# A change to a kernel

A Trainium2 kernel in raw Bass. Each change is traced through the code before it is run; then its result is given, and at the end why.

## The inputs

From the reference program:

~~~python
D_MODEL = 1024
BATCH = 1
SEQ = 256
DEPTH = 2
N_MIXERS = 2
N_SB_LAYERS = (DEPTH + 1) // 2
N_MLA_LAYERS = DEPTH // 2
Q_BLOCK = 128
EPS = 1e-6
SB_HEADS = 16
SB_HEAD_DIM = D_MODEL // SB_HEADS
MLA_HEADS = 16
MLA_Q_LORA = 256
MLA_KV_LORA = 128
MLA_NOPE_DIM = 64
MLA_ROPE_DIM = 32
MLA_V_DIM = 64
ROPE_THETA = 10000.0
D_FF = 2816
FFN_RESIDUAL_WEIGHT = 0.5
N_NORMS_PER_LAYER = 6
N_A_LAYERS = DEPTH // 2
N_B_LAYERS = DEPTH - N_A_LAYERS
M_HEADS = 4
M_DV = D_MODEL // M_HEADS
M_DK = M_DV // 2
M_CHUNK = 64
GATE_CAP = 15.0
M_QK_W = M_HEADS * M_DK
M_V_W = M_HEADS * M_DV
M_IN_COLS = 2 * M_QK_W + 2 * M_V_W + 2 * M_HEADS
M_SPLITS = [M_QK_W, 2 * M_QK_W, 2 * M_QK_W + M_V_W, 2 * M_QK_W + 2 * M_V_W, 2 * M_QK_W + 2 * M_V_W + M_HEADS]
A_HEAD_DIM = 64
A_Q_HEADS = D_MODEL // A_HEAD_DIM
A_KV_HEADS = 4
A_GROUP = A_Q_HEADS // A_KV_HEADS
WINDOW = 128
ROPE_DIM = A_HEAD_DIM // 4
ROPE_THETA_2 = 500000.0
D_FF_2 = 4 * D_MODEL
PLE_DIM = 256
LN_EPS = 1e-5
def setup_inputs(seed=0):
    out = dict(first_inputs(seed))
    for name, value in second_inputs(seed + 1).items():
        if name != "x":
            out[name + "_2"] = value
    return out
def setup_inputs(seed=0):
    import zlib
    import numpy as np
    out = dict(_drawn_inputs(seed))
    spreads = {}
    factors = {'a_b_igate_2': 64.0,
     'a_head_norm_g_2': 36.907,
     'kv_b_2': 8.0,
     'b_b_q_2': 50.167,
     'b_sinks_2': 8.0,
     'b_b_o_2': 4.262,
     'ple_b_gate_2': 8.0}
    for name, (base, spread) in spreads.items():
        noise = np.random.default_rng([zlib.crc32(name.encode()), seed]).standard_normal(out[name].shape)
        drawn = base * np.exp(spread * noise) if base else spread * noise
        out[name] = __import__('jax').numpy.asarray(drawn.astype(out[name].dtype))
    for name, factor in factors.items():
        out[name] = (out[name] * factor).astype(out[name].dtype)
    return out
~~~

## The kernel

This version passes the check below. Parts that the changes do not touch are left out, as marked.

~~~python
from contextlib import ExitStack
import numpy as np
import concourse.bass as bass
from concourse import mybir
F32 = mybir.dt.float32
F32R = mybir.dt.float32r
I32 = mybir.dt.int32
ALU = mybir.AluOpType
ACT = mybir.ActivationFunctionType
AX = mybir.AxisListType
P = 128
S = 256
T = S // P
D = 1024
KD = D // P
BANK = 512
RAW = 2
RING = 4
UNIT = 2048
# ... lines 20 to 26 left out
HEADS = 16
HD = 64
PAIRS = HEADS // 2
QB = 3 * P
NG = 12 * KD + 3
Q_LORA, KV_LORA, ROPE, NOPE = 256, 128, 32, 64
MLA_IN = Q_LORA + KV_LORA + ROPE
MLA_W = NOPE + ROPE
# ... lines 35 to 37 left out
M_HEADS = 4
M_DK = 128
# ... lines 40 to 52 left out
        self.eng, self.sem, self.n = eng, sem, 0
    def link(self, ins):
        self.n += 1
        ins.then_inc(self.sem, 1)
        self.eng.wait_ge(self.sem, self.n)
    def count(self, ins):
        self.n += 1
        ins.then_inc(self.sem, 1)
def inverse_frequencies(theta, width):
    return (np.float32(theta) ** (-(np.arange(0, width, 2, dtype=np.float32) / np.float32(width)))).astype(np.float32)
def build(nc, a, out):
    ctx = ExitStack()
    with ctx:
        def sb(name, shape, dt=F32):
            return ctx.enter_context(nc.sbuf_tensor(name, shape, dt))
        def sem(name):
            return ctx.enter_context(nc.semaphore(name))
        x = sb("x_rows", [P, T, D])
        xn = sb("scratch_rows", [P, T, D])
        xTh = sb("turned_high", [P, KD, S], F32R)
        xTl = sb("turned_low", [P, KD, S], F32R)
        raw = sb("weights_raw", [P, RAW, UNIT])
        whi = sb("weights_high", [P, RING, UNIT], F32R)
        wlo = sb("weights_low", [P, RING, UNIT], F32R)
# ... lines 77 to 81 left out
        gain_cols = sb("gain_columns", [P, NG])
        ident = sb("identity", [P, P])
        scales = sb("rms_scales", [P, T, P])
        eps = sb("eps", [P, 3])
        stat = sb("stat", [P, 64])
        work = sb("work", [P, 13312])
# ... lines 88 to 105 left out
        acc = ctx.enter_context(nc.psum_tensor("acc", [P, T, D], F32))
        wk = ctx.enter_context(nc.psum_tensor("wk", [P, 4, BANK], F32))
        landed = [sem(f"unit_landed_{s}") for s in range(RAW)]
        high_ready = sem("unit_high_ready")
        unit_ready = sem("unit_ready")
        unit_done = sem("unit_done")
# ... lines 112 to 136 left out
        act_chain = sem("act_chain")
# ... lines 138 to 145 left out
        trig_ready = sem("trig_ready")
# ... lines 147 to 168 left out
        def row_vectors(name, n):
            return {"ffn": lambda: [g[n // 2, 1 + 4 * (n % 2)]], "sb": lambda: [g[0, 3]], "mla": lambda: [g[1, 3]],
                    "mlstm": lambda: [a["a_head_norm_g_2"][0], a["mix_ln_g_2"][0], a["mix_ln_b_2"][0]],
                    "swa": lambda: [a["kv_b_2"], a["b_b_q_2"][0], a["b_b_o_2"][0], a["mix_ln_g_2"][1], a["mix_ln_b_2"][1]],
                    "mlp": lambda: [a["mlp_ln_g_2"][n], a["mlp_ln_b_2"][n]], "ple": lambda: [a["ple_b_gate_2"][n]]}[name]()
        VECTORS = [(v, s, j) for s, name in enumerate(STAGES)
                   for j, v in enumerate(row_vectors(name, STAGES[:s].count(name)))]
        plan, at = [], 0
        for n, name in enumerate(STAGES):
            plan.append((name, at, STAGES[:n].count(name)))
            at += STAGE_UNITS[name]
# ... lines 180 to 185 stand in the diff
            return U + (r if r < 2 else 2 * r - 2)
        def mlp_down_unit(U, r):
            return U + min(2 * r + 3, r + MG)
        sb_q = work[:, 0:2048].rearrange("p (j s) -> p j s", s=S)
        sb_k = work[:, 2048:4096].rearrange("p (j s) -> p j s", s=S)
        sb_v = work[:, 4096:6144].rearrange("p (t d) -> p t d", t=T)
        sb_a = work[:, 6144:6144 + 3 * QB].rearrange("p (b n) -> p b n", b=3)
        mla_q = work[:, 0:3072].rearrange("p (t h w) -> p t h w", t=T, h=HEADS)
        mla_qT = work[0:MLA_W, 3072:7168].rearrange("p (h s) -> p h s", s=S)
        mla_kT = work[0:MLA_W, 7168:11264].rearrange("p (h s) -> p h s", s=S)
# ... lines 196 to 220 left out
        sin1 = trig[:, 0:32].rearrange("p (t n) -> p t n", t=T)
        sin2 = trig[:, 32:48].rearrange("p (t n) -> p t n", t=T)
        cos1 = trig[:, 48:80].rearrange("p (t n) -> p t n", t=T)
        cos2 = trig[:, 80:96].rearrange("p (t n) -> p t n", t=T)
        NMAX, SUMS, RECIP, SINKX, SMALL = range(5)
# ... lines 226 to 232 stand in the diff
        ple_rows = work[:, 12800:13312].rearrange("p (t n) -> p t n", t=T)
        def rope(E, order, rows, sin, cos, n, at, tiles=range(T)):
            heads = rows.shape[2]
            shape = [P, T, heads, n]
            size = T * heads * n
            prods = [work[:, at + j * size:at + (j + 1) * size]
                     .rearrange("p (t h n) -> p t h n", t=T, h=heads) for j in range(4)]
            x1, x2 = rows[:, :, :, 0:n], rows[:, :, :, n:2 * n]
            for t in tiles:
                c = cos[:, t, :].unsqueeze(1).broadcast_to([P, heads, n])
                s_ = sin[:, t, :].unsqueeze(1).broadcast_to([P, heads, n])
                for dst, src, by in ((0, x1, c), (1, x2, s_), (2, x2, c), (3, x1, s_)):
                    last = E.tensor_tensor(prods[dst][:, t], src[:, t], by, ALU.mult)
                    if not (t == tiles[-1] and dst == 3):
                        order.count(last)
            order.link(last)
            for t in tiles:
                last = E.tensor_tensor(x1[:, t], prods[0][:, t], prods[1][:, t], ALU.subtract)
                order.count(last)
                last = E.tensor_tensor(x2[:, t], prods[2][:, t], prods[3][:, t], ALU.add)
                if t < tiles[-1]:
                    order.count(last)
            return last
# ... lines 256 to 258 left out
        def _(sp):
# ... lines 260 to 338 left out
        def _(pool):
# ... lines 340 to 343 left out
            nc.gpsimd.affine_select(out=ident[:, :], in_=ident[:, :], compare_op=ALU.not_equal, fill=1.0,
                                    base=0, pattern=[[-1, P]], channel_multiplier=1).then_inc(ident_ready, 1)
# ... lines 346 to 349 left out
            nc.gpsimd.affine_select(out=neg_tri[:, :], in_=neg_tri[:, :], compare_op=ALU.is_ge, fill=0.0,
                                    base=0, pattern=[[-1, P]], channel_multiplier=1).then_inc(masks_ready, 1)
            nc.gpsimd.affine_select(out=later[:, :], in_=later[:, :], compare_op=ALU.is_gt, fill=0.0,
                                    base=0, pattern=[[1, P]], channel_multiplier=-1).then_inc(masks_ready, 1)
            for col, theta, width in ((0, 10000.0, ROPE), (16, 500000.0, ROPE2)):
                for j, f in enumerate(inverse_frequencies(theta, width)):
                    ins = nc.gpsimd.memset(inv_freq[:, col + j:col + j + 1], float(f))
                    ins.then_inc(freq_ready, 1)
            for bias in (causal, window):
                nc.gpsimd.memset(bias[:, :], 0.0).then_inc(pool_chain, 1)
            pool.wait_ge(pool_chain, 6)
            for bias in (causal, window):
                d = diagonal(bias[:, :])
                nc.gpsimd.affine_select(out=d, in_=d, compare_op=ALU.is_ge, fill=MASKED, base=0,
                                        pattern=[[0, 2], [-1, P]], channel_multiplier=1).then_inc(bias_ready, 1)
            nc.gpsimd.affine_select(out=window[:, P:S], in_=window[:, P:S], compare_op=ALU.is_gt, fill=MASKED, base=0,
                                    pattern=[[1, P]], channel_multiplier=-1).then_inc(bias_ready, 1)
            for j, b in enumerate(("a_b_igate_2", "a_b_fgate_2")):
                pool.dma_start(gate_bias[:, j * M_HEADS:(j + 1) * M_HEADS],
                               a[b][0].partition_broadcast(P)).then_inc(ml["bias_loaded"], 16)
            pool.dma_start(sinks[:, :], a["b_sinks_2"][0].partition_broadcast(P)).then_inc(sinks_loaded, 16)
# ... lines 371 to 381 stand in the diff
                                          ).then_inc(mla_s["k_copied"], 1)
            def mlstm_stage(s, nv):
                if s:
                    pool.wait_ge(x_ready, T * s)
                order.count(nc.gpsimd.memset(ml_bound, 0.0))
                order.link(nc.gpsimd.memset(ml_select, 0.0))
                d = diagonal(ml_bound)
                nc.gpsimd.affine_select(out=d, in_=d, compare_op=ALU.is_ge, fill=MASKED, base=0,
                                        pattern=[[0, 2], [1, P]], channel_multiplier=-1).then_inc(ml["consts"], 1)
                sel = ml_select.rearrange("p (h n) -> p h n", n=P)
                nc.gpsimd.affine_select(out=sel, in_=sel, compare_op=ALU.not_equal, fill=-1.0, base=0,
                                        pattern=[[-1, M_HEADS], [0, P]], channel_multiplier=1).then_inc(ml["consts"], 1)
                pool.wait_ge(vec_loaded[nv % 3], 16 * (nv // 3 + 1))
                for t in range(T):
                    pool.wait_ge(ml["o_kept"], t + 1)
                    nc.gpsimd.tensor_tensor(ml_gate[:, t, :], ml_gate[:, t, :], vec[:, nv % 3, :],
                                            ALU.mult).then_inc(ml["gated"], 1)
            def swa_stage():
                pool.wait_ge(trig_ready, 1)
                pool.wait_ge(swa_s["rows_kept_v"], 1)
                k = swa_kv[:, :, 0:KV_HEADS * HD].rearrange("p t (h w) -> p t h w", w=HD)
                rope(nc.gpsimd, order, k[:, :, :, 0:ROPE2], sin2, cos2, ROPE2 // 2, 8192).then_inc(swa_s["roped"], 1)
                pool.wait_ge(swa_s["roped"], 1)
                pool.wait_ge(swa_s["rows_kept_v"], 2)
                rope(nc.gpsimd, order, swa_q[:, :, :, 0:ROPE2], sin2, cos2, ROPE2 // 2, 8192, [0]).then_inc(swa_s["roped"], 1)
            def vectors(upto):
                while sent[0] < min(upto, len(VECTORS)):
                    n = sent[0]
                    if n >= 3:
                        _, s, j = VECTORS[n - 3]
# ... lines 412 to 425 left out
            order = Chain(pool, pool_order)
# ... lines 427 to 440 left out
        def _(pe):
            def wait_unit(u):
                pe.wait_ge(unit_ready, u + 1)
            def product(dst, left, right, first, last):
                (lh, ll), (rh, rl) = left, right
                nc.tensor.matmul(dst, lh, rh, start=first, stop=False)
                nc.tensor.matmul(dst, lh, rl, start=False, stop=False)
                return nc.tensor.matmul(dst, ll, rh, start=False, stop=last)
# ... lines 449 to 538 left out
            def row_tile(u, dst, k0, t, n):
                wh, wl = slot(whi, u, 4), slot(wlo, u, 4)
                r = slice(t * P, (t + 1) * P)
                for k in range(4):
                    wait_turned(k0 + k, t)
                    mm = product(dst, (xTh[:, k0 + k, r], xTl[:, k0 + k, r]), (wh[:, k, 0:n], wl[:, k, 0:n]),
                                 k0 + k == 0, k0 + k == KD - 1)
                return mm
            def row_product(U, dst, halves=2, n=BANK, last=False, turn_second=None):
                for c in range(halves):
                    u = U + 2 * c
                    if c == 0 and turn_second is not None:
                        open_rows(u, lambda j, t: row_tile(u + j, dst(t, 0), 4 * j, t, n), turn_second)
                    elif last and c == halves - 1:
                        for t in range(T):
                            for h in range(2):
                                if t == 0:
                                    wait_unit(u + h)
                                mm = row_tile(u + h, dst(t, c), 4 * h, t, n)
                                if t == T - 1:
                                    mm.then_inc(unit_done, 1)
                            if t == 0:
                                mm.then_inc(result, 1)
                    else:
                        for h in range(2):
                            wait_unit(u + h)
                            for t in range(T):
                                mm = row_tile(u + h, dst(t, c), 4 * h, t, n)
                            mm.then_inc(unit_done, 1)
# ... lines 568 to 647 left out
            def attention(sm, qT, kT, v):
# ... lines 649 to 673 left out
                for h in range(HEADS):
                    if h + 2 < HEADS:
                        scores(h + 2)
                    turn_probs(h)
                    if h:
                        values(h - 1)
                values(HEADS - 1)
            def fill_free(sm, f):
                if f >= 4:
# ... lines 683 to 708 stand in the diff
                for j in range(PAIRS):
                    f = 2 + j
# ... lines 711 to 719 stand in the diff
                    for c in range(2):
                        h = slice(8 * c, 8 * c + 8)
                        mm = product(acc[:, t, c * BANK:(c + 1) * BANK], (xTh[:, 2, r], xTl[:, 2, r]),
# ... lines 723 to 729 stand in the diff
                pe.wait_ge(mla_s["v_kept"], 1)
                attention(mla_s, mla_qT, lambda h: mla_kT[:, h, :], lambda h, t: mla_v[:, t, h * HD:(h + 1) * HD])
            def turn_heads(sm, f0, rows, heads, width, shift=0):
                for j in range(heads // 2):
                    f = f0 + j
                    fill_free(sm, f)
                    for e in range(2):
                        for t in range(T):
                            mm = nc.tensor.transpose(wk[0:width, (f + shift) % 4, e * S + t * P:e * S + (t + 1) * P],
                                                     rows[:, t, 2 * j + e, :], ident[:, :])
                    mm.then_inc(sm["fill_ready"], 1)
            def mlstm_stage(U, turn_second):
# ... lines 742 to 744 left out
                wh, wl = slot(whi, u, 8), slot(wlo, u, 8)
# ... lines 746 to 750 left out
                mm.then_inc(unit_done, 1)
# ... lines 752 to 816 left out
            def ple_stage(U, n, turn_second):
# ... lines 818 to 821 left out
                for t in range(T):
# ... lines 823 to 825 left out
                    for k in range(2):
                        for c in range(2):
                            q = slice(c * BANK, (c + 1) * BANK)
                            dst = acc[:, 0, q] if t else wk[:, c, :]
# ... lines 830 to 839 left out
            for s, (name, U, n) in enumerate(plan):
                scaled = name in ("ffn", "sb", "mla")
                def turn_rows(t, m=m, s=s, rows=rows, scaled=scaled):
                    turn(m, x, lambda t: (scales_ready, T * rows + t + 1) if scaled else (x_ready, T * s - 1 + t), t, scaled)
                def turn_second(turn_rows=turn_rows):
                    turn_rows(1)
# ... lines 846 to 852 left out
                m, rows = m + 1, rows + scaled
# ... lines 854 to 869 left out
                if name in ("mla", "mlstm", "swa"):
                    turn_mixed(outs)
                    outs += 1
                    row_product(U + STAGE_UNITS[name] - 4, lambda t, c: acc[:, t, c * BANK:(c + 1) * BANK], last=True)
        @block.scalar
        def _(act):
            chain = Chain(act, act_chain)
            A = nc.scalar.activation
            next_unit, sums = [0], [0]
            def split(u):
# ... lines 880 to 886 stand in the diff
                    next_unit[0] += 1
            def root_mean_square(src, t, at, half=False):
                sums[0] += 1
                A(xn[:, t, :], src, ACT.Square, accum_out=stat[:, at:at + 1]).then_inc(squared, 1)
                act.wait_ge(squared, sums[0])
                A(stat[:, at + 2:at + 3], stat[:, at:at + 1], ACT.Sqrt, scale=(4.0 if half else 1.0) / D,
                  bias=eps[:, 1:2] if half else eps[:, 0:1]).then_inc(std_ready, 1)
            def keep_turned(m, gain, t):
                r = slice(t * P, (t + 1) * P)
                for b in range(KD // 2):
                    act.wait_ge(turned, KD * m + 4 * t + b + 1)
                    if gain is None:
                        A(xTh[:, 2 * b:2 * b + 2, r], wk[:, b, t * S:(t + 1) * S].rearrange("p (k s) -> p k s", k=2),
                          ACT.Copy).then_inc(turned_high, 1)
                    else:
                        for k in (2 * b, 2 * b + 1):
                            ins = A(xTh[:, k, r], wk[:, b, t * S + (k % 2) * P:t * S + (k % 2 + 1) * P], ACT.Copy,
                                    scale=gain[:, k:k + 1])
                        ins.then_inc(turned_high, 1)
            def keep_mixed(o):
                for b in range(KD // 2):
                    act.wait_ge(mix_turned, KD // 2 * o + b + 1)
                    A(xTh[:, 2 * b:2 * b + 2, :].rearrange("p k s -> p (k s)"), wk[:, b, :], ACT.Copy).then_inc(mix_high, 1)
            def enter_first(m, gain):
# ... lines 911 to 914 left out
                for t in range(T):
                    split_to(t + 1)
                    keep_turned(m, gain, t)
                    split_to(t + 2)
            def leave_rms(s, half, U, m, gain, scaled):
                act.preload_act_table_set("sqrt_and_others")
                act.wait_ge(result, s)
                root_mean_square(acc[:, 0, :], 0, 0, half)
                if scaled:
                    act.wait_ge(x_ready, T * s - 1)
# ... lines 925 to 934 stand in the diff
                    root_mean_square(x[:, 1, :], 1, 5)
                keep_turned(m, gain, 1)
            def leave_norm(norms, U, m):
                act.preload_act_table_set("sqrt_and_others")
                for t in range(T):
                    act.wait_ge(var_ready, T * norms + t + 1)
                    A(stat[:, 2 + t:3 + t], stat[:, 11 + 2 * t:12 + 2 * t], ACT.Sqrt,
                      bias=eps[:, 2:3]).then_inc(dev_ready, 1)
# ... lines 943 to 946 left out
            def leave_ple(n, U, m):
                act.preload_act_table_set("sigmoid_and_others")
                split_to(U + 2)
                for t in range(T):
                    act.wait_ge(ple_s["biased"], T * n + t + 1)
                    A(xn[:, t, :], xn[:, t, :], ACT.Sigmoid).then_inc(ple_s["gate"], 1)
# ... lines 953 to 956 left out
            def hidden_step(h, back, bank, buffer, func, unit, splits, last):
                act.wait_ge(unit_done, unit + 1)
# ... lines 959 to 1023 left out
            def pair_high(j):
                act.wait_ge(sbs["out_ready"], 2 * j + 2)
                A(xTh[:, j, :], acc[:, j % 2, 0:S], ACT.Copy).then_inc(sbs["out_high"], 1)
            def keep_fills(sm, fills, first, dst, width, shift=0):
                for f in fills:
                    if f % 2 == 0:
                        act.wait_ge(sm["fill_ready"], f - first + 1)
                        j = f - fills[0]
                        A(dst[0:width, 2 * j:2 * j + 2, :], wk[0:width, (f + shift) % 4, :].rearrange(
                            "p (e s) -> p e s", e=2), ACT.Copy).then_inc(sm["fill_a"], 1)
            def attention(sm, sink):
                def keep_probs(h):
# ... lines 1036 to 1038 left out
                    A(probs_T[:, h % 2, :], wk[:, 2 + h % 2, 0:QB], ACT.Copy).then_inc(sm["probs_kept"], 1)
                act.preload_act_table_set("natural_log_exp_and_others")
                for h in range(HEADS):
                    act.wait_ge(sm["max_ready"], h + 1)
                    for t, c in ((0, slice(0, P)), (1, slice(P, QB))):
                        e, at = hid[:, h % 3, c], 2 * h + t
                        ins = A(e, e, ACT.Exp, bias=att_stat[:, NMAX, at:at + 1], accum_out=att_stat[:, SUMS, at:at + 1])
                    ins.then_inc(sm["probs_ready"], 1)
                    if h:
                        keep_probs(h - 1)
                    if sink and h in (8, HEADS - 1):
                        c = slice(0, HEADS) if h == 8 else slice(HEADS, 2 * HEADS)
                        act.wait_ge(sm["sum_read"], (h + 1) // 8)
# ... lines 1052 to 1078 stand in the diff
                act.wait_ge(unit_done, U + 4)
                for t in range(T):
                    A(ml_gate[:, t, :], acc[:, t, :], ACT.Sigmoid).then_inc(ml["o_kept"], 1)
                split_to(U + 9)
                act.wait_ge(ml["biased"], 1)
                A(ml_small[:, 0:16], ml_small[:, 0:16], ACT.Tanh, scale=1.0 / GATE_CAP).then_inc(ml["tanh"], 1)
# ... lines 1085 to 1087 left out
                A(ml_small[:, 16:24], ml_small[:, 16:24], ACT.Ln, bias=1.0).then_inc(ml["log"], 1)
                split_to(U + 11)
                act.wait_ge(ml["m_ready"], 1)
                A(ML_FLOOR, ML_FLOOR, ACT.Exp, scale=-1.0).then_inc(ml["floor_ready"], 1)
                split_to(U + 13)
                for h in range(M_HEADS):
                    act.wait_ge(ml["bounded"], h + 1)
                    A(ml_decay[:, h, :], ml_decay[:, h, :], ACT.Exp).then_inc(ml["decay_ready"], 1)
                split_to(U + 14)
                for j in range(2):
                    act.wait_ge(unit_done, U + 10 + j)
                    A(ml_q[:, 2 * j:2 * j + 2, :].rearrange("p h s -> p (h s)"), wk[:, 1 + j, :], ACT.Copy,
                      scale=M_DK ** -0.5).then_inc(ml["q_kept"], 1)
# ... lines 1101 to 1113 left out
            for s, (name, U, n) in enumerate(plan + [(None, TOTAL, 0)]):
                scaled = name in ("ffn", "sb", "mla")
                gain = None
                if scaled:
                    col = {"ffn": (6 * (n // 2) + 4 * (n % 2)), "sb": 2, "mla": 8}[name] * KD
                    gain = gain_cols[:, col:col + KD]
# ... lines 1120 to 1149 left out
                if name in ("mla", "mlstm", "swa"):
                    keep_mixed(outs)
                    outs += 1
                    split_to(U + STAGE_UNITS[name] + 2)
        @block.vector
        def _(dve):
            chain = Chain(dve, dve_chain)
            V = nc.vector
# ... lines 1158 to 1165 stand in the diff
                    next_unit[0] += 1
            def keep_turned(m, gain, t):
                r = slice(t * P, (t + 1) * P)
                for b in range(KD // 2):
                    dve.wait_ge(turned_high, KD * m + 4 * t + b + 1)
                    if gain is None:
                        V.tensor_tensor(xTl[:, 2 * b:2 * b + 2, r], wk[:, b, t * S:(t + 1) * S].rearrange("p (k s) -> p k s", k=2),
                                        xTh[:, 2 * b:2 * b + 2, r].bitcast(F32), ALU.subtract).then_inc(turned_kept, 1)
                    else:
                        for k in (2 * b, 2 * b + 1):
                            ins = V.scalar_tensor_tensor(xTl[:, k, r], wk[:, b, t * S + (k % 2) * P:t * S + (k % 2 + 1) * P],
                                                         gain[:, k:k + 1], xTh[:, k, r].bitcast(F32),
                                                         ALU.mult, ALU.subtract)
                        ins.then_inc(turned_kept, 1)
            def keep_mixed(o):
                for b in range(KD // 2):
                    dve.wait_ge(mix_high, KD // 2 * o + b + 1)
                    V.tensor_tensor(xTl[:, 2 * b:2 * b + 2, :].rearrange("p k s -> p (k s)"), wk[:, b, :],
                                    xTh[:, 2 * b:2 * b + 2, :].rearrange("p k s -> p (k s)").bitcast(F32),
                                    ALU.subtract).then_inc(mix_kept, 1)
# ... lines 1186 to 1189 left out
            def scale_rows(t):
# ... lines 1191 to 1193 left out
                V.tensor_scalar(scales[:, t, :], ident[:, :], y, None, ALU.mult).then_inc(scales_ready, 1)
            def wait_result(s, U, t):
                if t == 0:
                    dve.wait_ge(result, s)
                else:
                    dve.wait_ge(unit_done, U)
            def enter_first(m, gain):
                for t in range(T):
                    scale_rows(t)
                for t in range(T):
# ... lines 1204 to 1210 stand in the diff
                    dve.wait_ge(squared, stds[0] + 1)
                    chain.count(V.tensor_tensor(xn[:, t, :], acc[:, t, :], vec[:, nv % 3, :], ALU.mult))
                def add(t):
                    V.scalar_tensor_tensor(x[:, t, :], xn[:, t, :], stat[:, 8 + t:9 + t], x[:, t, :],
                                           ALU.mult, ALU.add).then_inc(x_ready, 1)
                def inverse(t):
                    wait_std()
                    chain.link(V.reciprocal(stat[:, 8 + t:9 + t], stat[:, 2 + t:3 + t]))
                weighted(0)
                inverse(0)
                add(0)
                if scaled:
# ... lines 1223 to 1237 stand in the diff
                dve.wait_ge(act_ready, h + 1)
                e = hid[:, buffer, :]
                V.tensor_tensor(e, e, wk[:, bank, :], ALU.mult).then_inc(hidden_made, 1)
                if len(splits) == 3:
                    split(splits[1])
                dve.wait_ge(hidden_high, h + 1)
                V.tensor_tensor(hTl[:, buffer].rearrange("p k s -> p (k s)"), e,
                                hTh[:, buffer].rearrange("p k s -> p (k s)").bitcast(F32),
                                ALU.subtract).then_inc(hidden_ready, 1)
                for u in splits[2 if len(splits) == 3 else 1:]:
                    split(u)
            def open_hidden(U, H, r):
                split(U + 3)
                dve.wait_ge(unit_done, U + 2)
                if r == 1:
                    dve.wait_ge(act_ready, H + 1)
                    e = hid[:, 0, :].rearrange("p (t n) -> p t n", t=T)
                    V.tensor_tensor(e, e, acc[:, :, GW:2 * GW], ALU.mult).then_inc(hidden_made, 1)
                else:
                    for t in range(T):
                        dve.wait_ge(act_ready, H + t + 1)
                        V.tensor_tensor(hid[:, t, :], hid[:, t, :], acc[:, t, 0:BANK], ALU.mult).then_inc(hidden_made, 1)
# ... lines 1260 to 1266 left out
            def ffn(U, H):
                open_hidden(U, H, 1)
                for r in range(1, FG):
                    gate, up, _ = ffn_units(U, r)
# ... lines 1271 to 1281 left out
            def sb_stage(U):
                for j in range(12):
                    if j == 3:
                        dve.wait_ge(unit_done, U + 4)
                        for t in range(T):
                            ins = V.tensor_copy(sb_v[:, t, :], acc[:, t, :])
# ... lines 1288 to 1318 left out
            def keep_fills(sm, fills, first, dst, width, shift=0):
                for f in fills:
                    if f % 2:
                        dve.wait_ge(sm["fill_ready"], f - first + 1)
                        j = f - fills[0]
                        V.tensor_copy(dst[0:width, 2 * j:2 * j + 2, :], wk[0:width, (f + shift) % 4, :].rearrange(
                            "p (e s) -> p e s", e=2)).then_inc(sm["fill_v"], 1)
            def attention(sm, scale, bias, sink, mixed_before):
                def maxima(h):
# ... lines 1328 to 1333 left out
                    ins = V.tensor_reduce(both[:, 0:1], e[:, 0:P], AX.X, ALU.max, negate=True)
                    if sink:
                        chain.count(ins)
                    ins = V.tensor_reduce(both[:, 1:2], e[:, P:QB], AX.X, ALU.max, negate=True)
                    if sink:
                        chain.link(ins)
                        ins = V.tensor_scalar(both, both, minus_sinks[:, h:h + 1], None, ALU.min)
# ... lines 1341 to 1348 left out
                def outputs(c):
# ... lines 1350 to 1356 left out
                    for t in range(T):
                        ins = V.tensor_tensor(xn[:, t, c * BANK:(c + 1) * BANK].rearrange("p (h w) -> p h w", w=HD),
                                              acc[:, t, c * BANK:(c + 1) * BANK].rearrange("p (h w) -> p h w", w=HD),
                                              r[:, :, t:t + 1].broadcast_to([P, 8, HD]), ALU.mult)
                        if c:
                            ins.then_inc(mixed, 1)
                for h in range(HEADS):
                    maxima(h)
                    if h in (7, 15) and sink:
                        sink_terms(h // 8)
                    if h == 11:
# ... lines 1368 to 1407 stand in the diff
                split_to(U + 9)
                dve.wait_ge(ml["bias_loaded"], 32)
                dve.wait_ge(unit_done, U + 5)
                V.tensor_tensor(ml_pre, wk[:, 0, 0:16].rearrange("p (t n) -> p t n", t=T),
                                gate_bias[:, :].unsqueeze(1).broadcast_to([P, T, 8]), ALU.add).then_inc(ml["biased"], 1)
                dve.wait_ge(ml["tanh"], 1)
                chain.link(V.tensor_scalar(ml_small[:, 0:16], ml_small[:, 0:16], GATE_CAP, None, ALU.mult))
                forget = ml_pre[:, :, M_HEADS:8]
# ... lines 1416 to 1418 left out
                V.scalar_tensor_tensor(forget, forget, 0.0, ml_log, ALU.min, ALU.subtract).then_inc(ml["gates_ready"], 1)
# ... lines 1420 to 1439 left out
                for t in range(T):
                    ins = V.tensor_copy(ml_v[:, t, :], acc[:, t, :])
# ... lines 1442 to 1498 left out
                V.tensor_tensor(work[:, 0:D], acc[:, 0, :], vec[:, nv % 3, :], ALU.add).then_inc(swa_s["rows_kept_v"], 1)
# ... lines 1500 to 1591 left out
            V.tensor_copy(gain_cols[:, :], wk[:, 3, 0:NG]).then_inc(gains_kept, 1)
# ... lines 1593 to 1595 left out
            for s, (name, U, n) in enumerate(plan + [(None, TOTAL, 0)]):
                scaled = name in ("ffn", "sb", "mla")
                gain = None
                if scaled:
                    col = {"ffn": (6 * (n // 2) + 4 * (n % 2)), "sb": 2, "mla": 8}[name] * KD
                    gain = gain_cols[:, col:col + KD]
                if before is None:
# ... lines 1603 to 1609 stand in the diff
                if before == "ple":
                    leave_ple(s, U, plan[s - 1][2], nv, m)
                nv += VECTORS_USED[before] if before else 0
                before = name
                m += 1
# ... lines 1615 to 1647 left out
~~~

## The check

Each version is built for the chip and then run in the instruction-level simulator with its race detector on. The run must end, and the outputs must be finite and agree with the reference within bounds. A version can fail by a data race, a semaphore race, a deadlock, NaN or inf, wrong values, a read of memory that it has not written, or a refusal by the build. The simulator fills memory that was never written with NaN and refuses most reads of bytes that still belong to an earlier tile.

## Change 1, to the kernel above

~~~diff
--- before.py
+++ after.py
@@ -180,6 +180,17 @@
         TOTAL = at
         def slot(tensor, u, k):
             return tensor[:, u % tensor.shape[1], :].rearrange("p (k n) -> p k n", k=k)
+        NARROW = {}
+        for name, U, _ in plan:
+            if name == "mla":
+                NARROW.update({U: (4, MLA_IN), U + 1: (4, MLA_IN), U + 3: (2, BANK)})
+            if name == "mlstm":
+                NARROW[U + 4] = (8, 2 * M_HEADS)
+        def part(tensor, u):
+            if u not in NARROW:
+                return tensor[:, u % tensor.shape[1], :]
+            k, n = NARROW[u]
+            return slot(tensor, u, k)[:, :, 0:n]
         def ffn_units(U, r):
             return U + max(3 * r - 1, 0), U + max(3 * r, 1), U + 3 * r + 1
         def mlp_up_unit(U, r):
@@ -226,7 +237,7 @@
         ATT = ("rows_kept_v", "roped", "roped_v", "k_copied", "fill_ready", "fill_a", "fill_v", "v_kept", "scores_ready",
                "max_ready", "probs_ready", "probs_turned", "probs_kept", "out_ready", "sum_read", "sink_exp",
                "squares", "c_rows", "c_turned", "c_high", "c_kept")
-        mla_s = {n: sem("mla_" + n) for n in ATT}
+        mla_s = {n: sem("mla_" + n) for n in ATT + ("in_ready", "q_rows")}
         swa_s = {n: sem("swa_" + n) for n in ATT}
         p_loaded = sem("ple_rows_loaded")
         ple_s = {n: sem("ple_" + n) for n in ("turned", "high", "kept", "biased", "gate", "projected", "times")}
@@ -371,11 +382,10 @@
             def mla_stage():
                 pool.wait_ge(trig_ready, 1)
                 pool.wait_ge(mla_s["fill_a"], 1)
-                pool.wait_ge(mla_s["fill_v"], 1)
                 pool.wait_ge(mla_s["rows_kept_v"], 1)
-                rope(nc.gpsimd, order, mla_q[:, :, :, NOPE:MLA_W], sin1, cos1, ROPE // 2, 3072).then_inc(mla_s["roped"], 1)
+                rope(nc.gpsimd, order, mla_q[:, :, :, NOPE:MLA_W], sin1, cos1, ROPE // 2, 3072, [0]).then_inc(mla_s["roped"], 1)
                 pool.wait_ge(mla_s["roped"], 1)
-                pool.wait_ge(mla_s["c_kept"], 4)
+                pool.wait_ge(mla_s["c_kept"], 8)
                 for h, end in MLA_COPIES:
                     nc.gpsimd.tensor_copy(mla_kT[NOPE:MLA_W, h:end, :],
                                           mla_kT[NOPE:MLA_W, 0:1, :].broadcast_to([ROPE, end - h, S]),
@@ -683,26 +693,42 @@
                     kept = (f - 4) // 2 + 1
                     pe.wait_ge(sm["fill_a" if f % 2 == 0 else "fill_v"], kept)
             def mla_stage(U, turn_second):
-                row_product(U, lambda t, c: acc[:, t, 0:MLA_IN], halves=1, n=MLA_IN, turn_second=turn_second)
-                pe.wait_ge(mla_s["c_rows"], 1)
-                for bank, col, width in ((0, 0, P), (0, P, P), (1, 2 * P, P), (2, 3 * P, MLA_W)):
-                    for t in range(T):
-                        at = S if (bank == 0 and col) else 0
-                        mm = nc.tensor.transpose(wk[0:width, bank, at + t * P:at + (t + 1) * P],
-                                                 xn[:, t, col:col + width], ident[:, :])
+                def turn_c(t):
+                    pe.wait_ge(mla_s["c_rows"], t + 1)
+                    for dst, col, width in ((wk[:, 0, t * P:], 0, P), (wk[:, 0, S + t * P:], P, P), (wk[:, 1, t * P:], 2 * P, P),
+                                            (wk[0:MLA_W, 1, S + t * P:], 3 * P, MLA_W)):
+                        mm = nc.tensor.transpose(dst[:, 0:P], xn[:, t, col:col + width], ident[:, :])
                     mm.then_inc(mla_s["c_turned"], 1)
-                pe.wait_ge(mla_s["c_kept"], 4)
-                wait_unit(U + 2)
-                for u, dst, base in ((U + 2, lambda t, c: acc[:, t, c * BANK:(c + 1) * BANK], 2), (U + 3, lambda t, c: wk[:, t, :], 1)):
+                def q_tile(u, t, dsts):
                     wait_unit(u)
                     wh, wl = slot(whi, u, 2), slot(wlo, u, 2)
+                    r = slice(t * P, (t + 1) * P)
                     for k in range(2):
-                        for t in range(T):
-                            r = slice(t * P, (t + 1) * P)
-                            for c in range(base):
-                                n = slice(c * BANK, (c + 1) * BANK)
-                                mm = product(dst(t, c), (xTh[:, k, r], xTl[:, k, r]), (wh[:, k, n], wl[:, k, n]), k == 0, k == 1)
-                    mm.then_inc(unit_done, 1)
+                        for c, dst in enumerate(dsts):
+                            n = slice(c * BANK, (c + 1) * BANK)
+                            mm = product(dst, (xTh[:, k, r], xTl[:, k, r]), (wh[:, k, n], wl[:, k, n]), k == 0, k == 1)
+                    return mm
+                def q_first(t):
+                    return q_tile(U + 2, t, [acc[:, t, c * BANK:(c + 1) * BANK] for c in range(2)])
+                def q_rest(t):
+                    return q_tile(U + 3, t, [wk[:, 2 + t, :]])
+                for h in range(2):
+                    wait_unit(U + h)
+                    mm = row_tile(U + h, acc[:, 0, 0:MLA_IN], 4 * h, 0, MLA_IN)
+                mm.then_inc(mla_s["in_ready"], 1)
+                turn_second()
+                row_tile(U, acc[:, 1, 0:MLA_IN], 0, 1, MLA_IN).then_inc(unit_done, 1)
+                turn_c(0)
+                row_tile(U + 1, acc[:, 1, 0:MLA_IN], 4, 1, MLA_IN).then_inc(unit_done, 1)
+                pe.wait_ge(mla_s["c_kept"], 2)
+                q_first(0)
+                pe.wait_ge(mla_s["c_kept"], 4)
+                turn_c(1)
+                q_rest(0).then_inc(mla_s["q_rows"], 1)
+                pe.wait_ge(mla_s["c_kept"], 6)
+                q_first(1).then_inc(unit_done, 1)
+                q_rest(1).then_inc(unit_done, 1)
+                pe.wait_ge(mla_s["c_kept"], 8)
                 u = U + 4
                 wait_unit(u)
                 wh, wl = whi[:, u % RING, :], wlo[:, u % RING, :]
@@ -711,9 +737,9 @@
                     fill_free(mla_s, f)
                     for e in range(2):
                         c = slice((2 * j + e) * P, (2 * j + e + 1) * P)
-                        mm = product(wk[:, f % 4, e * S:(e + 1) * S], (wh[:, c], wl[:, c]), (xTh[:, 2, :], xTl[:, 2, :]), True, True)
+                        mm = product(wk[:, (f + 2) % 4, e * S:(e + 1) * S], (wh[:, c], wl[:, c]), (xTh[:, 2, :], xTl[:, 2, :]), True, True)
                     mm.then_inc(mla_s["fill_ready"], 1)
-                pe.wait_ge(mla_s["rows_kept_v"], 1)
+                pe.wait_ge(mla_s["rows_kept_v"], 2)
                 wh, wl = slot(whi, u, HEADS), slot(wlo, u, HEADS)
                 for t in range(T):
                     r = slice(t * P, (t + 1) * P)
@@ -723,7 +749,8 @@
                                      (wh[:, h, NOPE:P], wl[:, h, NOPE:P]), True, True)
                 mm.then_inc(unit_done, 1)
                 pe.wait_ge(mla_s["roped"], 1)
-                turn_heads(mla_s, 10, mla_q, HEADS, MLA_W)
+                pe.wait_ge(mla_s["roped_v"], 1)
+                turn_heads(mla_s, 10, mla_q, HEADS, MLA_W, 2)
                 pe.wait_ge(mla_s["fill_a"], 9)
                 pe.wait_ge(mla_s["fill_v"], 9)
                 pe.wait_ge(mla_s["k_copied"], 1)
@@ -880,7 +907,7 @@
                 act.wait_ge(landed[u % RAW], 16 * (u // RAW + 1))
                 if u >= RING:
                     act.wait_ge(unit_done, u - RING + 1)
-                A(whi[:, u % RING, :], raw[:, u % RAW, :], ACT.Copy).then_inc(high_ready, 1)
+                A(part(whi, u), part(raw, u), ACT.Copy).then_inc(high_ready, 1)
             def split_to(u):
                 while next_unit[0] < min(u, TOTAL):
                     split(next_unit[0])
@@ -925,10 +952,10 @@
                     root_mean_square(x[:, 0, :], 0, 4)
                 else:
                     keep_turned(m, gain, 0)
+                act.wait_ge(unit_done, U)
+                root_mean_square(acc[:, 1, :], 1, 1, half)
                 if scaled:
                     keep_turned(m, gain, 0)
-                act.wait_ge(unit_done, U)
-                root_mean_square(acc[:, 1, :], 1, 1, half)
                 split_to(U + 3)
                 if scaled:
                     act.wait_ge(x_ready, T * s)
@@ -1052,27 +1079,33 @@
                         A(att_stat[:, SMALL, c], att_stat[:, SINKX, c], ACT.Exp).then_inc(sm["sink_exp"], 1)
                 keep_probs(HEADS - 1)
             def mla_stage(U):
+                def squares(t):
+                    act.wait_ge(*((unit_done, U + 2) if t else (mla_s["in_ready"], 1)))
+                    for j, (at, width) in enumerate(((0, Q_LORA), (Q_LORA, KV_LORA))):
+                        chain.count(A(xn[:, t, at:at + width], acc[:, t, at:at + width], ACT.Square,
+                                      accum_out=stat[:, 16 + 2 * t + j:17 + 2 * t + j]))
+                    act.wait_ge(act_chain, chain.n)
+                    for j, width in enumerate((Q_LORA, KV_LORA)):
+                        A(stat[:, 20 + 2 * t + j:21 + 2 * t + j], stat[:, 16 + 2 * t + j:17 + 2 * t + j], ACT.Sqrt,
+                          scale=1.0 / width, bias=eps[:, 0:1]).then_inc(mla_s["squares"], 1)
+                def keep_c(t):
+                    r = slice(t * P, (t + 1) * P)
+                    act.wait_ge(mla_s["c_turned"], t + 1)
+                    for k, src in enumerate((wk[:, 0, t * P:(t + 1) * P], wk[:, 0, S + t * P:S + (t + 1) * P], wk[:, 1, r])):
+                        ins = A(xTh[:, k, r], src, ACT.Copy, scale=gain_cols[:, 96 + k:97 + k])
+                        if k:
+                            ins.then_inc(mla_s["c_high"], 1)
+                squares(0)
+                split_to(U + 4)
+                keep_c(0)
+                squares(1)
+                keep_c(1)
+                act.wait_ge(mla_s["q_rows"], 1)
+                A(work[:, D:D + BANK], wk[:, 2, :], ACT.Copy).then_inc(mla_s["fill_a"], 1)
                 split_to(U + 5)
-                act.wait_ge(unit_done, U + 2)
-                for j, (t, c) in enumerate([(t, c) for c in (slice(0, Q_LORA), slice(Q_LORA, Q_LORA + KV_LORA)) for t in range(T)]):
-                    ins = A(xn[:, t, c], acc[:, t, c], ACT.Square, accum_out=stat[:, 16 + j:17 + j])
-                    if j < 3:
-                        chain.count(ins)
-                chain.link(ins)
-                for c, width in ((16, Q_LORA), (18, KV_LORA)):
-                    A(stat[:, c + 4:c + 6], stat[:, c:c + 2], ACT.Sqrt, scale=1.0 / width,
-                      bias=eps[:, 0:1]).then_inc(mla_s["squares"], 1)
-                split_to(U + 6)
-                act.wait_ge(mla_s["c_turned"], 2)
-                A(xTh[:, 0, :], wk[:, 0, 0:S], ACT.Copy, scale=gain_cols[:, 96:97])
-                A(xTh[:, 1, :], wk[:, 0, S:2 * S], ACT.Copy, scale=gain_cols[:, 97:98]).then_inc(mla_s["c_high"], 1)
-                act.wait_ge(mla_s["c_turned"], 3)
-                A(xTh[:, 2, :], wk[:, 1, 0:S], ACT.Copy, scale=gain_cols[:, 98:99]).then_inc(mla_s["c_high"], 1)
-                act.wait_ge(unit_done, U + 4)
-                A(work[:, D:D + BANK], wk[:, 0, :], ACT.Copy).then_inc(mla_s["fill_a"], 1)
-                keep_fills(mla_s, range(2, 10), 2, mla_kT, NOPE)
+                keep_fills(mla_s, range(2, 10), 2, mla_kT, NOPE, 2)
                 split_to(U + 7)
-                keep_fills(mla_s, range(10, 18), 2, mla_qT, MLA_W)
+                keep_fills(mla_s, range(10, 18), 2, mla_qT, MLA_W, 2)
                 attention(mla_s, False)
             def mlstm_stage(U):
                 split_to(U + 8)
@@ -1158,8 +1191,7 @@
             next_unit = [0]
             def split(u):
                 dve.wait_ge(high_ready, u + 1)
-                V.tensor_tensor(wlo[:, u % RING, :], raw[:, u % RAW, :], whi[:, u % RING, :].bitcast(F32),
-                                ALU.subtract).then_inc(unit_ready, 1)
+                V.tensor_tensor(part(wlo, u), part(raw, u), part(whi, u).bitcast(F32), ALU.subtract).then_inc(unit_ready, 1)
             def split_to(u):
                 while next_unit[0] < min(u, TOTAL):
                     split(next_unit[0])
@@ -1204,7 +1236,7 @@
                     split_to(t + 1)
                     keep_turned(m, gain, t)
                     split_to(t + 2)
-            def leave_rms(s, U, nv, m, gain, scaled):
+            def leave_rms(s, U, nv, m, gain, scaled, ahead):
                 dve.wait_ge(vec_loaded[nv % 3], 16 * (nv // 3 + 1))
                 def weighted(t):
                     wait_result(s, U, t)
@@ -1223,15 +1255,15 @@
                     scale_rows(0)
                 else:
                     keep_turned(m, gain, 0)
+                weighted(1)
+                inverse(1)
                 if scaled:
                     keep_turned(m, gain, 0)
-                weighted(1)
-                inverse(1)
                 add(1)
                 if scaled:
                     scale_rows(1)
                 keep_turned(m, gain, 1)
-                split_to(U + 3)
+                split_to(U + ahead)
             def hidden_step(h, bank, buffer, unit, splits):
                 split(splits[0])
                 dve.wait_ge(unit_done, unit + 1)
@@ -1368,40 +1400,49 @@
                         outputs(0)
                 outputs(1)
             def mla_stage(U, outs):
+                k_rows = xn[:, :, 3 * P + NOPE:3 * P + MLA_W]
+                def rows(t):
+                    dve.wait_ge(mla_s["squares"], 2 * t + 2)
+                    chain.link(V.reciprocal(stat[:, 28 + 2 * t:30 + 2 * t], stat[:, 20 + 2 * t:22 + 2 * t]))
+                    chain.count(V.tensor_copy(k_rows[:, t], acc[:, t, 3 * P:MLA_IN]))
+                    chain.count(V.memset(xn[:, t, 3 * P:3 * P + NOPE], 0.0))
+                    chain.count(V.tensor_scalar(xn[:, t, 0:Q_LORA], acc[:, t, 0:Q_LORA], stat[:, 28 + 2 * t:29 + 2 * t],
+                                                None, ALU.mult))
+                    chain.link(V.tensor_scalar(xn[:, t, Q_LORA:3 * P], acc[:, t, Q_LORA:3 * P], stat[:, 29 + 2 * t:30 + 2 * t],
+                                               None, ALU.mult))
+                    dve.wait_ge(trig_ready, 1)
+                    rope(V, chain, k_rows.unsqueeze(2), sin1, cos1, ROPE // 2, 5632, [t]).then_inc(mla_s["c_rows"], 1)
+                def lows(t):
+                    r = slice(t * P, (t + 1) * P)
+                    for k, src in enumerate((wk[:, 0, t * P:(t + 1) * P], wk[:, 0, S + t * P:S + (t + 1) * P], wk[:, 1, r])):
+                        if k != 1:
+                            dve.wait_ge(mla_s["c_high"], 2 * t + 1 + k // 2)
+                        V.scalar_tensor_tensor(xTl[:, k, r], src, gain_cols[:, 96 + k:97 + k], xTh[:, k, r].bitcast(F32),
+                                               ALU.mult, ALU.subtract).then_inc(mla_s["c_kept"], 1)
+                    V.tensor_copy(mla_kT[NOPE:MLA_W, 0, r], wk[NOPE:MLA_W, 1, S + t * P:S + (t + 1) * P]).then_inc(mla_s["c_kept"], 1)
+                rows(0)
+                split_to(U + 3)
+                lows(0)
+                split_to(U + 4)
+                rows(1)
+                lows(1)
+                dve.wait_ge(mla_s["q_rows"], 1)
+                V.tensor_copy(work[:, 0:D], acc[:, 0, :]).then_inc(mla_s["rows_kept_v"], 1)
                 split_to(U + 5)
-                dve.wait_ge(mla_s["squares"], 2)
-                chain.link(V.reciprocal(stat[:, 28:32], stat[:, 20:24]))
-                chain.count(V.memset(xn[:, :, 3 * P:3 * P + NOPE], 0.0))
-                for t in range(T):
-                    chain.count(V.tensor_scalar(xn[:, t, 0:Q_LORA], acc[:, t, 0:Q_LORA], stat[:, 28 + t:29 + t], None, ALU.mult))
-                    chain.count(V.tensor_scalar(xn[:, t, Q_LORA:3 * P], acc[:, t, Q_LORA:3 * P], stat[:, 30 + t:31 + t],
-                                                None, ALU.mult))
-                k = xn[:, :, 3 * P + NOPE:3 * P + MLA_W]
-                chain.link(V.tensor_copy(k, acc[:, :, 3 * P:MLA_IN]))
-                dve.wait_ge(trig_ready, 1)
-                rope(V, chain, k.unsqueeze(2), sin1, cos1, ROPE // 2, 3072).then_inc(mla_s["c_rows"], 1)
-                split_to(U + 6)
-                dve.wait_ge(mla_s["c_high"], 1)
-                for k, at in ((0, 0), (1, S)):
-                    V.scalar_tensor_tensor(xTl[:, k, :], wk[:, 0, at:at + S], gain_cols[:, 96 + k:97 + k],
-                                           xTh[:, k, :].bitcast(F32), ALU.mult, ALU.subtract).then_inc(mla_s["c_kept"], 1)
-                dve.wait_ge(mla_s["c_high"], 2)
-                V.scalar_tensor_tensor(xTl[:, 2, :], wk[:, 1, 0:S], gain_cols[:, 98:99],
-                                       xTh[:, 2, :].bitcast(F32), ALU.mult, ALU.subtract).then_inc(mla_s["c_kept"], 1)
-                dve.wait_ge(mla_s["c_turned"], 4)
-                V.tensor_copy(mla_kT[NOPE:MLA_W, 0, :], wk[NOPE:MLA_W, 2, 0:S]).then_inc(mla_s["c_kept"], 1)
                 dve.wait_ge(unit_done, U + 4)
-                V.tensor_copy(work[:, 1536 + D:1536 + D + BANK], wk[:, 1, :]).then_inc(mla_s["fill_v"], 1)
-                for t in range(T):
-                    ins = V.tensor_copy(work[:, 1536 * t:1536 * t + D], acc[:, t, :])
-                ins.then_inc(mla_s["rows_kept_v"], 1)
-                keep_fills(mla_s, range(2, 10), 2, mla_kT, NOPE)
+                V.tensor_copy(work[:, 1536 + D:1536 + D + BANK], wk[:, 3, :]).then_inc(mla_s["fill_v"], 1)
+                V.tensor_copy(work[:, 1536:1536 + D], acc[:, 1, :]).then_inc(mla_s["rows_kept_v"], 1)
+                keep_fills(mla_s, range(2, 6), 2, mla_kT, NOPE, 2)
+                dve.wait_ge(mla_s["fill_v"], 1)
+                dve.wait_ge(mla_s["rows_kept_v"], 2)
+                rope(V, chain, mla_q[:, :, :, NOPE:MLA_W], sin1, cos1, ROPE // 2, 3072, [1]).then_inc(mla_s["roped_v"], 1)
+                keep_fills(mla_s, range(6, 10), 2, mla_kT[:, 4:], NOPE, 2)
                 split_to(U + 7)
                 dve.wait_ge(unit_done, U + 5)
                 for t in range(T):
                     ins = V.tensor_copy(mla_v[:, t, :], acc[:, t, :])
                 ins.then_inc(mla_s["v_kept"], 1)
-                keep_fills(mla_s, range(10, 18), 2, mla_qT, MLA_W)
+                keep_fills(mla_s, range(10, 18), 2, mla_qT, MLA_W, 2)
                 dve.wait_ge(bias_ready, 3)
                 attention(mla_s, MLA_W ** -0.5, causal, False, outs)
             def mlstm_stage(U):
@@ -1603,7 +1644,7 @@
                     enter_first(m, gain)
                     angles()
                 if before in ("ffn", "sb", "mla"):
-                    leave_rms(s, U, nv, m, gain, scaled)
+                    leave_rms(s, U, nv, m, gain, scaled, 2 if name == "mla" else 3)
                 if before in ("mlstm", "mlp", "swa"):
                     leave_norm(s, U, norms, nv + VECTORS_USED[before] - 2, nv + 2 if before == "swa" else None, m)
                     norms += 1
~~~

### Trace

1. The hunks, in order:
   - `NARROW`/`part` shrink what is split of some units (`whi`, `wlo`, `raw`).
   - `in_ready` and `q_rows` semaphores are added.
   - Pool `mla_stage` ropes only tile 0, drops the `fill_v` wait, and waits `c_kept` 8.
   - PE `mla_stage` works per tile (`acc`, `wk` banks 0-3, `c_rows`, `c_turned`, `unit_done`).
   - Fills move to bank `(f + 2) % 4`, with `rows_kept_v` 2, a `roped_v` wait and a turn shift of 2.
   - ACT and DVE split through `part`.
   - ACT and DVE `leave_rms` handle `acc[:, 1]` before `keep_turned(0)`, with `ahead`.
   - ACT `mla_stage` has `squares`, `keep_c` and the `wk[:, 2]` copy.
   - DVE `mla_stage` has `rows`, `lows`, a rope of tile 1, and `keep_fills` in two calls for `mla_kT`.

2. Narrow units. U and U+1 are viewed as 4 x 512 and columns 0:416 are split; `row_tile` reads `wh[:, k, 0:n]` with n = 416. U+3 is 2 x 1024 and 0:512 is split; `q_rest` passes one destination, so c = 0 and n = 0:512. Every read column is written. For mlstm U+4, 8 x 256 with 8 columns matches the 2*M_HEADS gates; its reader is left out.

3. `leave_rms`. ACT root-mean-square order stays acc0, x0, acc1, x1, so `squared` counts 1..4 keep their meaning. DVE uses `wait_std` in the order inverse(0), scale_rows(0), inverse(1), scale_rows(1), as before. `add(1)` reads `xn[:, 1]` and `stat[:, 9]` after the chain link in `inverse(1)`. ACT now waits `unit_done` U before keeping tile 0. That increment belongs to the preceding stage's products, which need no kept tile of this one. No cycle appears.

4. Does `ahead` = 2 starve PE? PE waits for units U and U+1 before `turn_second`, while DVE reaches `split_to(U + 2)` after `keep_turned(m, gain, 1)`, which needs that turn. This is safe only if the ffn stage already split U+1. The calls that decide it (DVE ffn tail) are left out, so no fault is shown.

5. PE and PSUM. `turn_c(0)` writes `wk` banks 0 and 1 after `row_tile(U, ..., 0, 1)`, whose `wait_turned` for k 0..3 covers the tile 1 halves of these two banks. DVE may still read banks 2 and 3; those are other banks, which the Trainium skill's PSUM page allows. `c_turned` rises once per tile: 1, 2. `squares` rises by 2 per tile and DVE waits 2 then 4. `c_high` is raised for k = 1 and 2, and DVE waits 1, 2, then 3, 4. `c_kept` is 4 per tile: PE waits 2 before `q_first(0)`, 4 before `turn_c(1)`, 6 before `q_first(1)`, and 8 at the end. `acc[:, 0]` is overwritten by `q_first(0)` after `c_rows` 1, when DVE has read it. `unit_done` reaches U+1, U+2, U+3 and U+4 in order.

6. Can ACT overwrite `xTh` too early? `keep_c(0)` touches tile 0 only, after `c_turned` 1, and both tile 0 products were issued before those transposes. `keep_c(1)` follows `c_turned` 2, after the last `row_tile`. This closes.

7. Q rows. `q_rest(0)` increments `q_rows`; MATMULs complete in order, so `q_first(0)` is done too. ACT copies `wk[:, 2]` into `work[:, 1024:1536]`, and DVE copies `acc[:, 0]` into 0:1024. Pool waits for both, then ropes tile 0. DVE ropes tile 1 after its own `fill_v` 1 and `rows_kept_v` 2. Both use scratch 3072:5120; with size 512, tile 0 has the first 256 of each product and tile 1 the second 256, so they are disjoint. The K rope scratch is 5632:5760, outside both.

8. Fill banks. f = 2 uses bank 0 and f = 3 bank 1, free after `c_kept` 8. f = 4 uses bank 2 and needs `fill_a` 1, which is ACT's copy of that bank. f = 5 uses bank 3 and needs `fill_v` 1. f = 6 uses bank 0 and needs `fill_a` 2, the keep of f = 2. f = 17 needs `fill_v` (13 // 2) + 1 = 7, the keep of f = 13 in the same bank. The totals are 1 + 8 = 9 on both, matching the final waits.

9. Where do the K fills land? PE puts heads 2j and 2j+1 in fill f = 2 + j, so f = 3, 5, 7, 9 hold heads 2-3, 6-7, 10-11, 14-15. `keep_fills` computes `j = f - fills[0]` and writes `dst[0:width, 2 * j:2 * j + 2, :]`.
   - First call, `range(2, 6)` with `mla_kT`: f = 3 gives j = 1, heads 2-3; f = 5 gives j = 3, heads 6-7. Correct.
   - Second call, `range(6, 10)` with `mla_kT[:, 4:]`: f = 7 gives j = 1, slice 2:4 of a view starting at head 4, hence heads 6-7. f = 9 gives j = 3, hence heads 10-11.

10. Does dimension 1 count heads, or pairs? `mla_kT` is rearranged `"p (h s) -> p h s"` with s = 256, and attention reads `mla_kT[:, h, :]`. It counts heads. Four fills had been passed, worth eight heads, yet the view starts at four. So heads 6-7 hold the keys of 10-11, heads 10-11 hold those of 14-15, and heads 14-15 get no NOPE rows at all. ACT's call keeps `range(2, 10)` and writes only heads 0-1, 4-5, 8-9, 12-13. Pool writes partitions 64:96 only.

11. What lies in heads 14-15, partitions 0:64? The bytes are `work` columns 7168 + 3584 = 10752 to 11264. Before mla, the printed `work` users are the sb views, ending at 6144 + 1152 = 7296; in mla, the K rope scratch goes up to 5760. `mla_qT` ends at 7168, and the Q rope scratch at 5120. No printed line writes 10752:11264 before mla; a few view definitions and prologue lines are left out. Unwritten SBUF is NaN in the simulator, so the scores of heads 14 and 15 contract over 64 NaN rows. If something left out had written there, the keys would be finite but wrong.

12. Could another fault come first? The second write of heads 6-7 follows the first on DVE with linked rope operations between, so no race is shown. The wrong head offset is certain on every schedule. The forecast is that NaN enters the scores of heads 14 and 15 and spreads through softmax into the output. Finite wrong values are the alternative if the columns were used earlier, and a report of an unwritten read is the other label for the same access.

Verdict before the run: it produces NaN or inf (chance of passing: 3 in 100).

### Result

The version read memory that it had not written, or went out of bounds.

~~~text
RuntimeError: Attempt to read data for sbuf tensor work (id: 23) accessed memory that's partially uninitialized
~~~

## Trying a fix

Steps 9 to 11 found this fault. The partially uninitialized tensor work is the score read of mla_kT heads 14 and 15: partitions 64:96 are written, 0:64 of columns 10752:11264 are not. Four fills hold eight heads, so the second view must start at head 8.

~~~diff
--- before.py
+++ after.py
@@ -1437,5 +1437,5 @@
                 dve.wait_ge(mla_s["rows_kept_v"], 2)
                 rope(V, chain, mla_q[:, :, :, NOPE:MLA_W], sin1, cos1, ROPE // 2, 3072, [1]).then_inc(mla_s["roped_v"], 1)
-                keep_fills(mla_s, range(6, 10), 2, mla_kT[:, 4:], NOPE, 2)
+                keep_fills(mla_s, range(6, 10), 2, mla_kT[:, 8:], NOPE, 2)
                 split_to(U + 7)
                 dve.wait_ge(unit_done, U + 5)
~~~

With the view at head 8, fill 7 lands in heads 10-11 and fill 9 in heads 14-15, while the first call keeps 2-3 and 6-7. With the even fills, all 16 heads are written once. Sixteen heads end exactly at the view's end, and no count or wait changes. The remaining risk is a second fault that the stopped run could not show; the printed counts make it unlikely. Chance of passing: 89 in 100.

The patched version passed the check.

The pass confirms that the start of the second view was the fault: one number changed and the refused read is gone. The patch cures it and gives up nothing, since the rope of tile 1 still stands between the two calls. `fills[0]` inside `keep_fills` is another place to mend: the caller would pass the base of each destination, 2 for `mla_kT` and 10 for `mla_qT`, and the whole view. That the refused read was of head 14 or 15 is inferred; the message names neither. The patched version was not run on a chip.

## Why change 1 failed

The deciding rule is index arithmetic in the code: `j = f - fills[0]` restarts at each call, so the destination view must start at the fills already passed times two heads per fill. The removed single call over `range(2, 10)` kept one base, which gave j = 5 and 7 for the last two odd fills. Refusing the read is the simulator's rule.

A chip would be harmed too (not run): heads 6-7 and 10-11 carry other heads' keys, and heads 14-15 use leftover bytes.

The trace in hindsight. The cause was found, but the forecast of how it shows was not right. Steps 9 and 10 decided it, and they hold.

Step 12 is false in "The forecast is that NaN enters the scores of heads 14 and 15 and spreads through softmax": the simulator refused the read, so no NaN from it reached a score. Step 11's "contract over 64 NaN rows" is false for the same reason. Step 12 named that report only as an alternative.

The result settles step 11's doubt whether left-out lines had written the columns: at least some bytes of the refused read were unwritten. Step 4 rested on the left-out ffn tail and step 5 on the left-out `wait_turned`; the patched version passed with both unchanged.

To carry over. When one loop of buffer fills is split into two calls whose index restarts at the first element of the range, check that the second destination view starts at fills already passed times heads per fill, and list every head written before the first read.
